# A change to a kernel

A Trainium2 kernel in Tile. Each change is traced through the code before it is run; then its result is given, and at the end why.

## The inputs

From the reference program:

~~~python
D_MODEL = 1024
BATCH = 1
SEQ = 1024
DEPTH = 1
D_MIX = D_MODEL
D_MLSTM = D_MIX // 2
N_MLSTM_HEADS = 4
MLSTM_HEAD_DIM = D_MLSTM // N_MLSTM_HEADS
D_NA = D_MIX - D_MLSTM
N_NA_HEADS = 8
NA_HEAD_DIM = D_NA // N_NA_HEADS
GRID_W = 64
WIN_H_MAX = 8
WIN_W = 16
CHUNK = 128
CONV_W = 3
N_GATE = 4 * N_MLSTM_HEADS
D_FF = 4 * D_MODEL
D_PLE = 256
RMS_EPS = 1e-6
SPLITS = (D_MLSTM, D_MLSTM, D_MLSTM, D_MLSTM, N_GATE, D_NA, D_NA, D_NA)
D_IN_PROJ = sum(SPLITS)
kernel_name = "hybrid_mlstm_natten_block"
_first_inputs = setup_inputs
_narrow_inputs = setup_inputs
~~~

The reference program's inputs, by name, type and shape:

~~~text
x: float32 [1, 1024, 1024]
p: float32 [1, 1, 1024, 256]
norm1_g: float32 [1, 1024]
w_in: float32 [1, 1024, 3600]
conv_w: float32 [1, 3, 1024]
conv_b: float32 [1, 1024]
gate_b: float32 [1, 16]
mlstm_norm_g: float32 [1, 4, 128]
q_norm_g: float32 [1, 8, 64]
k_norm_g: float32 [1, 8, 64]
rpb: float32 [1, 8, 15, 31]
w_out: float32 [1, 1024, 1024]
norm2_g: float32 [1, 1024]
w_ff1: float32 [1, 1024, 4096]
w_ff2: float32 [1, 4096, 1024]
ple_norm_g: float32 [1, 1024]
w_ple_gate: float32 [1, 1024, 1024]
w_ple_up: float32 [1, 256, 1024]
~~~

## The kernel

This version passes the check below. Parts that the changes do not touch are left out, as marked.

~~~python
from contextlib import ExitStack, contextmanager
import numpy as np
import concourse.bacc as _bacc
import concourse.bass as bass
import concourse.tile as tile
from concourse import mybir
from concourse._compat import with_exitstack
from concourse.bass_utils import run_bass_kernel_spmd
F32 = mybir.dt.float32
F32R = mybir.dt.float32r
AF = mybir.ActivationFunctionType
ALU = mybir.AluOpType
PSUM = bass.MemoryType.PSUM
DRAM = bass.MemoryType.DRAM
P = 128
# ... lines 16 to 25 stand in the diff
FF = 4096
NEG = -1.0e30
# ... lines 28 to 39 stand in the diff
    V, S, G, TE = nc.vector, nc.scalar, nc.gpsimd, nc.tensor
    def dump(name, ap):
        if name in dbg:
            nc.sync.dma_start(dbg[name], ap)
    cp = ctx.enter_context(tc.tile_pool(name="cp", bufs=1))
    big = ctx.enter_context(tc.tile_pool(name="big", bufs=1))
    wp_ctx = tc.tile_pool(name="wp", bufs=2)
    wp = wp_ctx.__enter__()
    dr = ctx.enter_context(tc.tile_pool(name="dr", bufs=1, space=DRAM))
    pmm = ctx.enter_context(tc.tile_pool(name="pmm", bufs=3, space=PSUM))
    def utile(name):
        return big.tile([P, T], F32R, tag="u", bufs=16, name=name)
    def utile32(name):
        return big.tile([P, T], F32, tag="u", bufs=16, name=name)
    def htile(name, dt=F32):
        return big.tile([P, T], dt, tag="h", bufs=8, name=name)
    def mmps(name):
        return pmm.tile([P, 512], F32, tag="mm", name=name)
    vec = cp.tile([P, NVEC], F32, name="vec")
    x_raw = {}
    def vcol(off, j):
        return vec[:, off + j : off + j + 1]
    cn = cp.tile([P, NCON], F32, name="cn")
    ident = cn[:, C_ID : C_ID + P]
# ... lines 64 to 67 left out
    S.activation(warm, ones[:, 0:1], AF.Copy)
    mhalf = cp.tile([P, 64], F32, name="mhalf")
    V.memset(mhalf, -0.5)
    qgs = cp.tile([P, 4], F32, name="qgs")
# ... lines 72 to 78 stand in the diff
    zd = [dr.tile([P, FF // 256, T], F32, name=f"zd{i}") for i in range(3)]
# ... lines 80 to 87 stand in the diff
        with ExitStack() as st:
            for n in names:
                st.enter_context(tc.issue_after(mark[n]))
            yield
# ... lines 92 to 106 stand in the diff
    def wview(w, k0, k1, c0, c1):
        return w[k0 * P : k1 * P, c0:c1].rearrange("(k p) n -> p k n", p=P)
    def passes(ahi, alo, bhi, blo):
        return ((ahi, bhi), (ahi, blo), (alo, bhi))
    def sumsq_to_rstd(acc, cols, name):
        n = len(cols)
        ps = mmps(name + "ps")
        for i in range(n):
            TE.matmul(ps[:, i : i + 1], acc[:, i * P : (i + 1) * P], ones[:, 0:1], start=True, stop=True)
        ms = cp.tile([P, KT], F32, tag="ms", name=name + "ms", bufs=2)
        mark["ms"] = V.tensor_scalar(ms[:, :n], ps[:, :n], 1.0 / D, EPS, op0=ALU.mult, op1=ALU.add).ins
        rs = cp.tile([P, KT], F32, tag="rs", name=name + "rs", bufs=2)
        mark["rs"] = G.tensor_tensor(rs[:, :n], ms[:, :n], mhalf[:, :n], op=ALU.pow).ins
        return rs
    def bcast_rstd(rs, cols, name, ps_=None):
# ... lines 122 to 136 stand in the diff
            B[nm, j] = hi, lo
        b11, b12, b21, b22 = h1[:, 0:512], h1[:, 512:], h2[:, 0:512], h2[:, 512:]
        d1, t3, t2, t4 = ta[:, 0:512], ta[:, 512:], tb[:, 0:512], tb[:, 512:]
        if own:
            block("11", b11, g1)
            block("21", b21, g2)
        S.activation(t3, b12, AF.Copy, scale=g1)
        V.scalar_tensor_tensor(t3, b22, g2, t3, op0=ALU.mult, op1=ALU.subtract)
# ... lines 145 to 157 stand in the diff
            mark["ld"] = nc.sync.dma_start(r.rearrange("p (k n) -> p k n", n=P), srcs[f]).ins
            raw.append(r)
        a11, a12, a21, a22 = raw[0][:, 0:512], raw[0][:, 512:], raw[1][:, 0:512], raw[1][:, 512:]
        w = {}
        def put(t_, n, names, x_):
            hi, lo = split(wp, t_, n, "w", f"{nm}_{x_}")
            v = lambda y_: y_.rearrange("p (s k n) -> p s k n", k=4, n=P)
            for i, y_ in enumerate(names):
                w[y_] = v(hi)[:, i], v(lo)[:, i]
        put(raw[0], T, ("11", "12"), "a")
        E_.tensor_tensor(s1, a21, a22, op=ALU.add)
# ... lines 169 to 194 stand in the diff
            p5 = prod("s1", "t1")
            add(c12, c12, p5)
            add(u2, u2, p5)
    nps = [0]
    def ps_mix(pool, tag):
        def ps_(name):
            nps[0] += 1
            return mmps(name) if nps[0] % 8 in (5, 6, 7) else pool.tile([P, 512], F32, tag=tag, name=name)
        return ps_
    uhi, ulo = [], []
    gates = cp.tile([P, KT, 16], F32, name="gates")
# ... lines 206 to 221 stand in the diff
            js = slice(j * P, (j + 1) * P)
            ps = mmps(f"{nm}p{j}")
            for k in range(KT):
                wh, wl = ws[k // 4]
                for i, (a, b) in enumerate(passes(uhi[k][:, js], ulo[k][:, js], wh[:, k % 4], wl[:, k % 4])):
                    mm = TE.matmul(ps[:, :256], a, b, start=k == 0 and i == 0, stop=k == KT - 1 and i == 2)
            mark["tk"] = mm.ins
            t_ = pj.tile([P, 256], F32, tag="B", name=f"{nm}t{j}", bufs=3)
            evac(t_, ps[:, :256], j)
            yield
    def tok_halves(ws, nm, evac):
        pss = [(mmps(f"{nm}p{j}") if j > 4 else m0p.tile([P, 512], F32, tag="m0", name=f"{nm}p{j}"))[:, :256] for j in range(KT)]
        for k in range(KT):
            wh, wl = ws[k // 4]
            for j in range(KT):
                js = slice(j * P, (j + 1) * P)
                ps = pss[j]
                for i, (a, b) in enumerate(passes(uhi[k][:, js], ulo[k][:, js], wh[:, k % 4], wl[:, k % 4])):
                    TE.matmul(ps, a, b, start=k == 0 and i == 0, stop=k == KT - 1 and i == 2)
                if k == KT - 1:
                    evac(pj.tile([P, 256], F32, tag="B", name=f"{nm}t{j}", bufs=3), ps, j)
            yield
# ... lines 244 to 258 stand in the diff
            hi = m0.tile([P, KT, 272], F32R, tag="tmh", name="g0h")
            lo = m0.tile([P, KT, 272], F32R, tag="tml", name="g0l")
            def put(ks, cs, raw):
                S.activation(hi[:, ks, cs], raw, AF.Copy)
                V.tensor_tensor(lo[:, ks, cs], raw, hi[:, ks, cs].bitcast(F32), op=ALU.subtract)
            for k in range(0, KT, 2):
                raw = wp.tile([P, 2, 256], F32, tag="wr", name=f"g0r{k}", bufs=3)
# ... lines 266 to 270 left out
                    raw = wp.tile([P, KT, 16], F32, tag="wr", name="g0rg", bufs=3)
# ... lines 272 to 275 left out
            xr = wp.tile([P, T], F32, tag="wh", name=f"xr{k}")
# ... lines 277 to 283 left out
                sq = wp.tile([P, T], F32, tag="wl", name=f"sq{k}")
# ... lines 285 to 292 left out
            prw = wp.tile([P, T], F32, tag="wr", name=f"praw{k}", bufs=3)
# ... lines 294 to 306 left out
        for e in range(8):
            up = htile(f"up{e}")
            es = slice(e * P, (e + 1) * P)
            for hf in range(2):
                hs = slice(hf * 512, (hf + 1) * 512)
                ps = psq(f"up{e}_{hf}") if e < 4 else m0p.tile([P, 512], F32, tag="m0", name=f"up{e}_{hf}")
                for k in range(2):
                    (wh, wl), (ph, pl) = pu["u", k], pu["p", k]
                    for i, (a, b) in enumerate(passes(wh[:, es], wl[:, es], ph[:, hs], pl[:, hs])):
                        TE.matmul(ps, a, b, start=k == 0 and i == 0, stop=k == 1 and i == 2)
                S.activation(up[:, hs], ps, AF.Copy)
            ups.append(up)
        g0w = g0_weights(load_x)
# ... lines 320 to 326 stand in the diff
            for i, (a, b) in enumerate(passes(uhi[k][:, js], ulo[k][:, js], g0w[0][:, k], g0w[1][:, k])):
                TE.matmul(ps[:, :272], a, b, start=k == 0 and i == 0, stop=k == KT - 1 and i == 2)
        def v_evac(q):
            def evac(t_, ps, j):
                mark["ev"] = S.activation(t_, ps, AF.Copy, scale=rs1[:, j : j + 1]).ins
                nc.sync.dma_start(vd[j * P : (j + 1) * P, q * 256 : (q + 1) * 256], t_)
            return evac
        pss = [m0p.tile([P, 512], F32, tag="m0", name=f"tmp0_{j}") for j in range(5)]
# ... lines 335 to 338 left out
        rs1 = sumsq_to_rstd(acc, range(KT), "n1")
# ... lines 340 to 344 left out
            v_evac(0)(pj.tile([P, 256], F32, tag="B", name=f"v0t{j}", bufs=3), pss[j][:, :256], j)
# ... lines 346 to 348 left out
    def run(it, n=None):
        for i, _ in enumerate(it):
            if n is not None and i == n - 1:
                return
    qk_m, na, B1 = {}, {}, {}
    with tc.tile_pool(name="pq", bufs=1) as pq:
# ... lines 355 to 370 left out
            s1 = pq.tile([P, 512], F32, tag="s1", name=f"s1q_{c}")
# ... lines 372 to 397 left out
        def na_ssq(t):
            sq = na[t]
            pss = mmps(f"ns{t}")
# ... lines 401 to 403 left out
            V.tensor_scalar(ms, pss[:, 0:16], 1.0 / 64, EPS, op0=ALU.mult, op1=ALU.add)
            G.tensor_tensor(ms, ms, mhalf[:, 0:16], op=ALU.pow)
            na[t] = ms
        def na_store(t):
            pst = mmps(f"nt{t}")
            TE.transpose(pst[:16, 0:P], na[t], ident)
            rT = pj.tile([P, 256], F32, tag="B", name=f"nrT{t}", bufs=3)[:16, :P]
# ... lines 411 to 432 stand in the diff
            g5 = gates.rearrange("p c (d t h) -> p d t h c", d=2, t=2)
            lf = sc_[0:P, 0:64].rearrange("p (d h c) -> p d h c", d=2, h=4)
            ab = sc_[0:P, 64:128].rearrange("p (d h c) -> p d h c", d=2, h=4)
            wv_ = sc_[0:P, 128:192].rearrange("p (d h c) -> p d h c", d=2, h=4)
            rc_ = sc_[0:P, 192:256].rearrange("p (d h c) -> p d h c", d=2, h=4)
            for d_ in range(2):
                V.tensor_copy(lf[:, d_], g5[:, d_, 1])
# ... lines 440 to 482 left out
            MP = gk["MP"]
# ... lines 484 to 513 left out
            MT_ = pj.tile([P, 256], F32, tag="B", name="MT_", bufs=3)[:, :P]
# ... lines 515 to 531 left out
        tb = tables()
# ... lines 533 to 562 left out
    y_m = []
# ... lines 564 to 566 left out
    with tc.tile_pool(name="m1", bufs=2) as m1:
# ... lines 568 to 601 left out
            kt = m1.tile([P, 8, P], F32, tag="kt", name=f"kt{h}")
# ... lines 603 to 614 left out
        def mlstm_sweeps(h):
            y, vh, Es, qw, kt = heads.pop(h)
            hh = m1.tile([P, 8, P], F32, tag="hh", name=f"hh{h}", bufs=2)
            ms = m1.tile([P, 8], F32, tag="hms", name=f"hms{h}")
            st = [None, None]
            seen = set()
            for i in range(8):
# ... lines 622 to 627 stand in the diff
                    C = st[d_]
                    col = slice(o + c, o + c + 1)
                    num = m1p.tile([P, 129], F32, tag="num", name=f"num{h}_{d_}_{c}", bufs=2)
                    if i:
                        TE.matmul(num, qw[d_][:, c], C, start=True, stop=False)
                    pe_last = TE.matmul(num, Es[d_][:, c], vh[:, c, 0:129], start=i == 0, stop=True)
# ... lines 634 to 638 left out
                        Cn = m1.tile([P, 129], F32, tag="C", name=f"C{h}_{d_}_{c}", bufs=4)
# ... lines 640 to 651 left out
                    else:
                        V.scalar_tensor_tensor(hh[:, c], num[:, 0:P], den[:, 1:2], hh[:, c], op0=ALU.mult, op1=ALU.add)
                        sq = m1.tile([P, P], F32, tag="hsq", name=f"hsq{h}_{c}", bufs=2)
                        S.activation(sq, hh[:, c], AF.Square, accum_out=ms[:, c : c + 1])
            V.tensor_scalar(ms, ms, 1.0 / P, EPS, op0=ALU.mult, op1=ALU.add)
            rs = m1.tile([P, 8], F32, tag="hrs", name=f"hrs{h}")
            G.tensor_tensor(rs, ms, mhalf[:, 0:8], op=ALU.pow)
            heads[-1 - h] = y, rs, hh
        def mlstm_finish(h):
# ... lines 661 to 674 stand in the diff
        na_ssq(6)
        run(nv0)
        mlstm_front2(0)
# ... lines 678 to 680 left out
        for h in range(4):
# ... lines 682 to 684 left out
            if h < 3:
                mlstm_front2(h + 1)
                run(o0) if h == 0 else run(o1, 5) if h == 1 else run(o1)
            if h < 2:
                mlstm_front(h + 2)
            if h == 1:
# ... lines 691 to 700 stand in the diff
    if dbg.get("stop") == "m1":
# ... lines 702 to 748 stand in the diff
                pv = m2p.tile([P, 4, P], F32, tag="pv", name=f"pv{pr}_{rb}", bufs=1)
                for cb in range(4):
# ... lines 751 to 779 stand in the diff
                        pT = m2.tile([P, 3, P], F32, tag="pT", name=f"pT{pr}_{u}_{s}", bufs=2)
                        if s:
                            V.tensor_copy(pT[: 4 * kw], pt[: 4 * kw])
                        else:
                            S.activation(pT[: 4 * kw], pt[: 4 * kw], AF.Copy)
                        pts.append(pT)
# ... lines 786 to 838 stand in the diff
    ffp_ctx = tc.tile_pool(name="ffp", bufs=5, space=PSUM)
    ffp = ffp_ctx.__enter__()
    ps_ = ps_mix(ffp, "ff")
# ... lines 842 to 851 stand in the diff
            else:
                t_ = utile(f"b{nm}_{j}").rearrange("p (a b) -> p a b", a=2)
# ... lines 854 to 872 stand in the diff
            n = e1 - e0
            for s, f in enumerate(rows):
                nc.sync.dma_start(raw[:, s * n : (s + 1) * n], w_ff2[f * P : (f + 1) * P, e0:e1])
            return raw
        def w2_blocks(i, c):
            wr = wp, "wr", 3
# ... lines 879 to 888 left out
                hl = wp.tile([P, T], F32R, tag="wh", name=f"w2h0_{c}"), wp.tile([P, T], F32R, tag="wl", name=f"w2l0_{c}")
# ... lines 890 to 894 left out
            if i == 1:
                src = sk.pop(c)
            elif i == 2:
                src = w2raw(i, c, (2 * c + 1, 2 * c), 0, 512, *wr)
            else:
                src = w2raw(i, c, (4 * c + 1, 4 * c + 3), 512, D, *wr)
            return split(wp, src, T, "w", f"w2_{i}_{c}")
        def zsplit(raw, hi, lo, src):
            nc.sync.dma_start(raw, src)
            S.activation(hi, raw, AF.Copy)
# ... lines 905 to 911 stand in the diff
            z = zt.pop(c)
            for z_ in z:
                V.scalar_tensor_tensor(z_, z_, 0.0, Rb, op0=ALU.max, op1=ALU.mult)
                S.activation(z_, z_, AF.Square)
            b11, b12, b21, b22 = z[0][:, 0:512], z[0][:, 512:], z[1][:, 0:512], z[1][:, 512:]
# ... lines 917 to 923 stand in the diff
            G.tensor_tensor(t3, b22, b12, op=ALU.subtract)
            G.tensor_tensor(t2, t3, b11, op=ALU.add)
            put(0, 1, t2)
            put(1, 1, t3)
            G.tensor_tensor(b12, b12, b11, op=ALU.subtract)
# ... lines 929 to 953 stand in the diff
            if c == NC_ - 1:
                pre += [ff2_early(1), ff2_early(2)]
            if c:
                finish(c)
    with tc.tile_pool(name="ff2", bufs=2) as ff2:
# ... lines 959 to 961 left out
        def zload(i, c):
            t_ = [ff2.tile([P, T], dt, tag=x_, name=f"{x_}{i}_{c}") for x_, dt in (("zr", F32), ("zh", F32R), ("zl", F32R))]
# ... lines 964 to 1000 left out
        def norm_half(hf, e0=0, e1=8):
            hs = slice(hf * 512, (hf + 1) * 512)
            if e0 == 0:
                acc3[hf] = ff2.tile([P, 512], F32, tag="acc", name=f"acc3_{hf}")
# ... lines 1005 to 1013 left out
                    sq = ff2.tile([P, 512], F32, tag="sq", name=f"sq3_{hf}_{e}")
# ... lines 1015 to 1019 left out
            raw = wp.tile([P, T], F32, tag="wr", name=nm + "r", bufs=3)
# ... lines 1021 to 1041 left out
        op, _ = ff2_sweep(2, 0, ("P2", "P1"), pre, {}, 0)
        op, _ = ff2_sweep(0, 1, ("P3", "P6"), op, {}, 2)
        op, _ = ff2_sweep(1, 3, ("P5", "P7"), op, {}, 1)
# ... lines 1045 to 1047 left out
        _, pe_last = ff2_sweep(3, None, ("P4",), op, between, 4)
# ... lines 1049 to 1070 left out
def _constants():
    i = np.arange(P)
    c = np.zeros((P, NCON), np.float32)
    c[:, C_ID : C_ID + P] = np.eye(P)
    c[:, C_TF : C_TF + P] = i[:, None] <= i[None, :]
    c[:, C_TB : C_TB + P] = i[:, None] >= i[None, :]
    c[:, C_MF : C_MF + P] = np.where(i[:, None] <= i[None, :], 0.0, -NEG)
# ... lines 1078 to 1089 stand in the diff
    a = lambda t: np.asarray(t)
    cols = lambda t: a(t).reshape(-1, P).T
# ... lines 1092 to 1104 stand in the diff
    arrays = _pack(**inputs)
    nc = _bacc.Bacc("TRN2", target_bir_lowering=False, num_devices=1)
    aps = [
        nc.dram_tensor(n, v.shape, mybir.dt.from_np(v.dtype), kind="ExternalInput").ap()
        for n, v in arrays.items()
    ]
    outT = nc.dram_tensor("outT", (D, T), F32, kind="ExternalOutput").ap()
# ... lines 1112 to 1115 left out
~~~

## The check

Each version is built for the chip and then run in the instruction-level simulator with its race detector on. The run must end, and the outputs must be finite and agree with the reference within bounds. A version can fail by a data race, a semaphore race, a deadlock, NaN or inf, wrong values, a read of memory that it has not written, or a refusal by the build. The simulator fills memory that was never written with NaN and refuses most reads of bytes that still belong to an earlier tile. Tile gives a tile its slot at its first write; tiles of one tag take their slots in the order in which the code first writes them, while other ready work may be reordered; a deadlock over slots is found when the kernel is built.

## Change 1, to the kernel above

~~~diff
--- before.py
+++ after.py
@@ -16,10 +16,13 @@
 T = 1024
 D = 1024
 KT = 8
-NFILL = 1
 NB0 = 3
 LAG = 3
 FINI = 2
+NV1 = 2
+PREP0 = (1, 3, 5)
+PREPU = (1, 3, 5)
+FILLU = ((1, 1, 1, 1, 1, 1, 0, 0), (0, 1, 0, 1, 0, 1, 0, 1), (1, 0, 1, 0, 1, 0, 1, 0), (1,) * 8)
 TBC = (1, 2, 3, 4)
 ORD = ('n0', 'm1', 'n1', 'm2', 'n2', 'm3', 'n3', 'm0')
 GMC = (0, 2, 3, 4, 5)
@@ -28,12 +31,12 @@
 EPS = 1e-6
 KC0 = (0, 8, 24, 40)
 KW = (24, 32, 32, 24)
-V_G1, V_G2, V_G3, V_CW, V_CB, V_QG, V_KG = 0, 8, 16, 24, 48, 56, 60
-NVEC = 64
+V_G1, V_G2, V_G3, V_CW, V_CB, V_QG, V_KG, V_NG = 0, 8, 16, 24, 48, 56, 60, 64
+NVEC = 68
 C_ID, C_TF, C_TB, C_MF, C_MB, C_BLK, C_CM = 0, 128, 256, 384, 512, 640, 768
-NCON = 768 + sum(KW)
+NCON = 768 + KW[0] + KW[1]
 @with_exitstack
-def tile_block(ctx, tc, xT, pT, w_in, w_out, w_ff1, w_ff2, w_gate, w_up, vecs, gate_b, ng, rpbp, con,
+def tile_block(ctx, tc, xT, pT, w_in, w_out, w_ff1, w_ff2, w_gate, w_up, vecs, gate_b, rpbp, con,
                outT, dbg=None):
     nc = tc.nc
     dbg = dbg or {}
@@ -72,7 +75,7 @@
     Rb = cp.tile([P, T], F32, name="Rb")
     vd = dr.tile([T, 512], F32, name="vd")
     ogd = dr.tile([T, 512], F32, name="ogd")
-    nvd = dr.tile([T, 512], F32, name="nvd")
+    nvd = dr.tile([4, 64, 4, 4, P], F32, name="nvd")
     qnd = [dr.tile([P, T], F32, name=f"qnd{t}") for t in range(8)]
     upd = [dr.tile([P, T], F32, name=f"upd{e}") for e in range(8)]
     mqd = [dr.tile([P, T], F32, name=f"mqd{t}") for t in range(8)]
@@ -80,8 +83,8 @@
     zd.append(dr.tile([P, FF // 256, 512], F32, name="zd3"))
     Md = dr.tile([P, P], F32, name="Md")
     rnd = [dr.tile([16, P], F32, name=f"rnd{t}") for t in range(8)]
-    tabI = [dr.tile([P, 15 * KW[cb]], F32, name=f"tabI{cb}") for cb in range(4)]
-    tabU = [dr.tile([P, 15 * KW[cb]], F32, name=f"tabU{cb}") for cb in range(4)]
+    tabI = [dr.tile([P, 30 * KW[cb]], F32, name=f"tabI{cb}") for cb in range(2)]
+    tabU = [dr.tile([P, 30 * KW[cb]], F32, name=f"tabU{cb}") for cb in range(2)]
     mark = {}
     @contextmanager
     def after(*names):
@@ -92,15 +95,18 @@
     def split(pool, raw, n, tag, name, bufs=None, act_hi=True, lo_eng=None, hl=None):
         hi, lo = hl or [pool.tile([P, n], F32R, tag=tag + x_, name=name + x_, bufs=bufs) for x_ in "hl"]
         if act_hi:
-            S.activation(hi, raw, AF.Copy)
+            mark["hi"] = S.activation(hi, raw, AF.Copy).ins
         else:
             V.tensor_copy(hi, raw)
         mark["lo"] = (lo_eng or V).tensor_tensor(lo, raw, hi.bitcast(F32), op=ALU.subtract).ins
         return hi, lo
-    def load_w(src, kt, n, name, pool=None, tag="w", act_hi=True, hl=None):
+    def load_w(src, kt, n, name, pool=None, tag="w", act_hi=True, inplace=False):
         pool = pool or wp
-        raw = pool.tile([P, kt * n], F32, tag=tag + "r", name=name + "r", bufs=3)
+        raw = lo = pool.tile([P, kt * n], F32R if inplace else F32, tag=tag + "r", name=name + "r", bufs=3)
+        if inplace:
+            raw = lo.bitcast(F32)
         mark["ld"] = nc.sync.dma_start(raw.rearrange("p (k n) -> p k n", n=n), src).ins
+        hl = (pool.tile([P, kt * n], F32R, tag=tag + "h", name=name + "h"), lo) if inplace else None
         hi, lo = split(pool, raw, kt * n, tag, name, act_hi=act_hi, hl=hl)
         v = lambda t: t.rearrange("p (k n) -> p k n", n=n)
         return v(hi), v(lo)
@@ -122,15 +128,14 @@
         for i0 in range(0, len(cols), 4):
             pr = (ps_ or mmps)(f"{name}R{i0}")
             for i in range(i0, i0 + 4):
-                TE.matmul(pr[:, (i - i0) * P : (i - i0 + 1) * P], rs[:, i : i + 1].broadcast_to([P, P]), ident,
-                          start=True, stop=True)
+                TE.transpose(pr[:, (i - i0) * P : (i - i0 + 1) * P], rs[:, i : i + 1].broadcast_to([P, P]), ident)
             S.activation(Rb[:, cols[i0] * P : (cols[i0] + 4) * P], pr, AF.Copy)
-    def sw_blocks(j, h1, h2, g1, g2, ta, tb, alloc, B, own):
-        def block(nm, src, g):
+    def sw_blocks(j, h1, h2, g1, g2, ta, tb, alloc, B, own, E_=None):
+        def block(nm, src, g, E_=V):
             hi, lo = alloc(nm, j)
             if g is None:
                 S.activation(hi, src, AF.Copy)
-                V.tensor_tensor(lo, src, hi.bitcast(F32), op=ALU.subtract)
+                E_.tensor_tensor(lo, src, hi.bitcast(F32), op=ALU.subtract)
             else:
                 S.activation(hi, src, AF.Copy, scale=g)
                 V.scalar_tensor_tensor(lo, src, g, hi.bitcast(F32), op0=ALU.mult, op1=ALU.subtract)
@@ -145,13 +150,13 @@
         V.scalar_tensor_tensor(t2, b11, g1, t3, op0=ALU.mult, op1=ALU.add)
         if own:
             block("22", b22, g2)
-        block("t2", t2, None)
+        block("t2", t2, None, E_ or V)
         G.tensor_tensor(d1, b12, b11, op=ALU.subtract)
         block("t3", t3, None)
         block("t1", d1, g1)
         V.scalar_tensor_tensor(t4, b21, g2, t2, op0=ALU.mult, op1=ALU.subtract)
-        block("t4", t4, None)
-    def sw_prep(nm, srcs, s1, E_):
+        block("t4", t4, None, E_ or V)
+    def sw_prep(nm, srcs, s1, E_, mid=None):
         raw = []
         for f in range(2):
             r = wp.tile([P, T], F32, tag="wr", name=f"{nm}_{f}r", bufs=3)
@@ -169,26 +174,36 @@
         E_.tensor_tensor(a21, a11, a21, op=ALU.subtract)
         E_.tensor_tensor(a11, s1, a11, op=ALU.subtract)
         E_.tensor_tensor(a12, a12, a11, op=ALU.subtract)
+        if mid:
+            mid()
         put(raw[0], T, ("s2", "s4"), "b")
         put(raw[1], T, ("s3", "22"), "c")
         w["ins"] = mark["lo"]
         put(s1, 512, ("s1",), "d")
         return w
     def sw_prods(nm, w, B, z, part, ps_):
-        def prod(an, bn):
-            ps = ps_(f"{nm}_{an}_{bn}")
-            for j in range(4):
+        pss = {}
+        def prod(an, bn, js=range(4)):
+            ps = pss.get(an)
+            if ps is None:
+                ps = pss[an] = ps_(f"{nm}_{an}_{bn}")
+            elif js[-1] == 3:
+                js = (3,)
+            for j in js:
                 for i, (x_, y_) in enumerate(passes(w[an][0][:, j], w[an][1][:, j], *B[bn, j])):
                     TE.matmul(ps, x_, y_, start=j == 0 and i == 0, stop=j == 3 and i == 2)
             return ps
         def add(o, a, b):
             mark["add"] = V.tensor_tensor(o, a, b, op=ALU.add).ins
         c11, c12, c21, u2 = z[0][:, 0:512], z[0][:, 512:], z[1][:, 0:512], z[1][:, 512:]
-        if part == 0:
+        if part == 2:
+            for an, bn in (("11", "11"), ("12", "21"), ("s2", "t2"), ("s4", "22")):
+                prod(an, bn, range(3))
+        if part != 1:
             S.activation(u2, prod("11", "11"), AF.Copy)
             add(c11, u2, prod("12", "21"))
             add(u2, u2, prod("s2", "t2"))
-        else:
+        if part:
             add(c12, u2, prod("s4", "22"))
             add(u2, u2, prod("s3", "t3"))
             add(c21, u2, prod("22", "t4"))
@@ -206,16 +221,14 @@
     gk = {n: cp.tile([P, 64], F32, name=n) for n in ("aa", "MP", "wpv", "wj", "enm")}
     pj_ctx = tc.tile_pool(name="pj", bufs=2)
     pj = pj_ctx.__enter__()
-    ngb = pj.tile([P, 512], F32, name="ngb", bufs=1)
     gbb = pj.tile([P, 16], F32, name="gbb", bufs=1)
     m0p_ctx = tc.tile_pool(name="m0p", bufs=5, space=PSUM)
     m0p = m0p_ctx.__enter__()
     psq = ps_mix(m0p, "m0")
-    def tok_proj(c0, nm, evac, steps=None, big_w=False):
+    def tok_proj(c0, nm, evac, steps=None, inplace=False):
         ws = []
         for k in (0, 4):
-            hl = [htile(f"{nm}_{k}{x_}", F32R) for x_ in "hl"] if big_w else None
-            ws.append(load_w(wview(w_in, k, k + 4, c0, c0 + 256), 4, 256, f"{nm}_{k}", hl=hl))
+            ws.append(load_w(wview(w_in, k, k + 4, c0, c0 + 256), 4, 256, f"{nm}_{k}", inplace=inplace))
         return (steps or tok_steps)(ws, nm, evac)
     def tok_steps(ws, nm, evac):
         for j in range(KT):
@@ -244,15 +257,16 @@
     def proj_o(q, steps=None):
         cs = slice(q * 256, (q + 1) * 256)
         def evac(t_, ps, j):
-            S.activation(t_, ps, AF.Sigmoid, scale=rs1[:, j : j + 1])
-            V.tensor_tensor(t_, t_, ngb[:, cs], op=ALU.mult)
+            S.activation(t_, ps, AF.Copy, scale=rs1[:, j : j + 1])
             nc.sync.dma_start(ogd[j * P : (j + 1) * P, cs], t_)
         return tok_proj(1536 + q * 256, f"o{q}", evac, steps)
-    def proj_nv(q, big_w=False):
+    def proj_nv(q, inplace=False):
         def evac(t_, ps, j):
             S.activation(t_, ps, AF.Copy, scale=rs1[:, j : j + 1])
-            nc.sync.dma_start(nvd[j * P : (j + 1) * P, q * 256 : (q + 1) * 256], t_)
-        return tok_proj(3088 + q * 256, f"nv{q}", evac, big_w=big_w)
+            r = 2 * (j % 2)
+            nc.sync.dma_start(nvd[r : r + 2, :, 2 * q : 2 * q + 2, j // 2].rearrange("r c p e -> (r c) p e"),
+                              t_.rearrange("t (p e) -> t p e", e=P))
+        return tok_proj(3088 + q * 256, f"nv{q}", evac, inplace=inplace)
     with tc.tile_pool(name="m0", bufs=2) as m0:
         acc = wp.tile([P, T], F32, tag="wl", name="acc")
         def g0_weights(interleave):
@@ -320,7 +334,6 @@
         for e in range(8):
             nc.gpsimd.dma_start(upd[e], ups[e])
         nc.sync.dma_start(cn, con)
-        nc.sync.dma_start(ngb, ng.broadcast_to([P, 512]))
         nc.sync.dma_start(gbb, gate_b.broadcast_to([P, 16]))
         def g0_mm(ps, k, j):
             js = slice(j * P, (j + 1) * P)
@@ -411,22 +424,25 @@
             V.tensor_copy(rT, pst[:16, 0:P])
             nc.sync.dma_start(rnd[t], rT)
         def tables():
-            for cb in range(4):
+            for cb in range(2):
                 kw = KW[cb]
-                tu = pj.tile([P, 480], F32, tag="tu", name=f"tu{cb}", bufs=1)[:, : 15 * kw].rearrange("p (a b) -> p a b", b=kw)
-                G.memset(tu[:, 0, 0:1], 0.0)
-                co = C_CM + sum(KW[:cb])
-                c_off = KC0[cb] - 16 * cb + 8
-                for h in range(8):
-                    src = bass.AP(rpbp.tensor, rpbp.offset + h * 15 * 47 + c_off, [[1, 16], [47, 15], [1, kw]])
-                    nc.sync.dma_start(tu[h * 16 : (h + 1) * 16], src)
+                tu = pq.tile([P, 960], F32, tag="tu", name=f"tu{cb}", bufs=1)[:, : 30 * kw].rearrange("p (a s b) -> p a s b", s=2, b=kw)
+                G.memset(tu[:, 0, 0, 0:1], 0.0)
+                co = C_CM + cb * KW[0]
+                for i, b in enumerate((cb, 3 - cb)):
+                    c_off = KC0[b] - 16 * b + 8
+                    for h in range(8):
+                        src = bass.AP(rpbp.tensor, rpbp.offset + h * 15 * 47 + c_off, [[1, 16], [47, 15], [1, kw]])
+                        p0 = i * 64 + h // 2 * 16
+                        nc.sync.dma_start(tu[p0 : p0 + 16, :, h % 2], src)
+                    yield
+                tf = tu.rearrange("p a s b -> p (a s) b")
+                V.tensor_tensor(tf, tf, cn[:, None, co : co + kw].broadcast_to([P, 30, kw]), op=ALU.add)
+                nc.gpsimd.dma_start(tabU[cb], tu.rearrange("p a s b -> p (a s b)"))
                 yield
-                V.tensor_tensor(tu, tu, cn[:, None, co : co + kw].broadcast_to([P, 15, kw]), op=ALU.add)
-                nc.gpsimd.dma_start(tabU[cb], tu.rearrange("p a b -> p (a b)"))
-                yield
-                V.memset(tu[:, 0:3], NEG)
-                V.memset(tu[:, 11:15], NEG)
-                nc.gpsimd.dma_start(tabI[cb], tu.rearrange("p a b -> p (a b)"))
+                V.memset(tf[:, 0:6], NEG)
+                V.memset(tf[:, 22:30], NEG)
+                nc.gpsimd.dma_start(tabI[cb], tu.rearrange("p a s b -> p (a s b)"))
                 yield
         def gate_math():
             sc_ = htile("gsc")
@@ -622,6 +638,8 @@
                 if i == FINI and h:
                     with tc.issue_after(pe_last.ins), tc.issue_after(dve_last.ins):
                         mlstm_finish(h - 1)
+                if h == 3 and i in PREP0:
+                    next(pre)
                 for d_ in range(2):
                     o = d_ * 32 + h * 8
                     c = 7 - i if d_ else i
@@ -661,14 +679,64 @@
             y, rs, hh = heads.pop(-1 - h)
             ogs = m1.tile([P, 8, P], F32, tag="ogs", name=f"ogs{h}", bufs=1)
             nc.sync.dma_start(ogs, ogd[:, h * P : (h + 1) * P].rearrange("(c p) e -> p c e", p=P))
+            S.activation(ogs, ogs, AF.Sigmoid)
             for g in range(2):
                 pt = m1p.tile([P, 4, P], F32, tag="t", name=f"py{h}_{g}")
                 for c in range(4 * g, 4 * g + 4):
                     V.scalar_tensor_tensor(hh[:, c], hh[:, c], rs[:, c : c + 1], ogs[:, c], op0=ALU.mult, op1=ALU.mult)
                     TE.transpose(pt[:, c - 4 * g], hh[:, c], ident)
-                S.activation(y[:, g * 512 : (g + 1) * 512], pt.rearrange("p c l -> p (c l)"), AF.Copy)
+                S.activation(y[:, g * 512 : (g + 1) * 512], pt.rearrange("p c l -> p (c l)"), AF.Copy, scale=vcol(V_NG, h))
             y_m.append(y)
             dump(f"y{h}", y)
+        nat = {}
+        def unit_order(t_, rb):
+            v = t_.rearrange("p (b r c i) -> p b c r i", b=2, r=8, c=4)[:, rb]
+            return v[:, :, ::-1, ::-1]
+        uo = lambda t_: t_.rearrange("p c (r i) -> p c r i", i=16)
+        def natten_prep(pr, tl):
+            kr, qr = (tl("raw", f"{x_}r{pr}") for x_ in "kq")
+            def normed(t, raw):
+                rb_ = tl("nrn", f"nr{t // 2}{t % 2}")
+                nc.sync.dma_start(rb_, rnd[t].rearrange("(h c) l -> h (c l)", h=2)[:, None, :].broadcast_to([2, 64, T]))
+                gcol = vcol(V_KG, pr) if t % 2 else qgs[:, pr : pr + 1]
+                V.scalar_tensor_tensor(raw, raw, gcol, rb_, op0=ALU.mult, op1=ALU.mult)
+            for t, raw in ((2 * pr + 1, kr), (2 * pr, qr)):
+                nc.sync.dma_start(raw, qnd[t])
+            yield
+            hp = (slice(0, 64), slice(64, 128))
+            def put(d_, src):
+                nc.gpsimd.dma_start(d_, src)
+            normed(2 * pr + 1, kr)
+            kh = tl("kh", f"kh{pr}")
+            S.activation(kh, kr, AF.Copy)
+            kl = tl("kl", f"kl{pr}")
+            V.tensor_tensor(kl, kr, kh.bitcast(F32), op=ALU.subtract)
+            kk = [tl("kq", f"kk{pr}_{s}") for s in range(2)]
+            for s in range(2):
+                put(kk[s][hp[s]], kh[hp[s]])
+                put(kk[s][hp[1 - s]], kl[hp[s]])
+            yield
+            normed(2 * pr, qr)
+            qh = tl("qh", f"qh{pr}")
+            ql = tl("ql", f"ql{pr}")
+            for rb in range(2):
+                qh_ = uo(qh.rearrange("p (c l) -> p c l", l=P)[:, rb * 4 : rb * 4 + 4])
+                V.tensor_copy(qh_, unit_order(qr, rb))
+                V.tensor_tensor(uo(ql[rb]), unit_order(qr, rb), qh_.bitcast(F32), op=ALU.subtract)
+            qq = [tl("kq", f"qq{pr}_{s}") for s in range(2)]
+            for s in range(2):
+                put(qq[s][0:64], qh[hp[s]])
+                put(qq[s][64:128], qh[hp[s]])
+            nat[pr] = kk, qq, ql
+            yield
+        def m1tile(kind, name):
+            if kind in ("raw", "nrn"):
+                return htile(name)
+            if kind in ("kq", "kl"):
+                return htile(name, F32R)
+            t_ = wp.tile([P, T], F32R, tag="wr" if kind == "ql" else "wl", name=name, bufs=3 if kind == "ql" else None)
+            return [t_.rearrange("p (b c l) -> p b c l", b=2, l=P)[:, rb] for rb in range(2)] if kind == "ql" else t_
+        pre = natten_prep(0, m1tile)
         mlstm_front(0)
         nv0 = proj_nv(0)
         run(nv0, 4)
@@ -691,10 +759,10 @@
                 for t in todo:
                     na_store(t)
             if h == 2:
+                nv1 = proj_nv(1)
                 na_store(6)
                 na_store(7)
-        nv1 = proj_nv(1, True)
-        run(nv1, 2)
+        run(nv1, NV1)
         with after("tk"):
             mlstm_finish(3)
     m1p_ctx.__exit__(None, None, None)
@@ -702,47 +770,16 @@
         return
     yhi, ylo = [], []
     with tc.tile_pool(name="m2", bufs=2) as m2, tc.tile_pool(name="m2p", bufs=2, space=PSUM) as m2p:
-        for h in range(4):
-            a, b = utile(f"yh{h}"), utile(f"yl{h}")
-            S.activation(a, y_m[h], AF.Copy)
-            V.tensor_tensor(b, y_m[h], a.bitcast(F32), op=ALU.subtract)
-            yhi.append(a)
-            ylo.append(b)
-        nv3 = nvd.rearrange("(r c) e -> r c e", c=64)
         def load_vw(pr):
             vw = m2.tile([P, 4, 4, P], F32, tag="vw", name=f"vw{pr}")
             for cb in range(4):
-                kw = KW[cb]
-                for rc in range(4):
-                    nc.sync.dma_start(vw[0 : 4 * kw, rc, cb, :],
-                                      nv3[rc * 4 : rc * 4 + 4, KC0[cb] : KC0[cb] + kw, pr * P : (pr + 1) * P])
+                nc.sync.dma_start(vw[0 : 4 * KW[cb], cb], nvd[:, KC0[cb] : KC0[cb] + KW[cb], pr])
             return vw
-        def unit_order(t_, rb):
-            v = t_.rearrange("p (b r c i) -> p b c r i", b=2, r=8, c=4)[:, rb]
-            return v[:, :, ::-1, ::-1]
-        hres = []
-        pv_last = [None]
-        TQ = (nc.sync, nc.gpsimd)
-        def natten_pair(pr):
-            vw = load_vw(pr)
-            qr = m2.tile([P, T], F32, tag="nraw", name=f"qr{pr}")
-            kr = m2.tile([P, T], F32, tag="nraw", name=f"kr{pr}")
-            for t, raw in ((2 * pr, qr), (2 * pr + 1, kr)):
-                nc.sync.dma_start(raw, qnd[t])
-                rb_ = m2.tile([P, T], F32, tag="nrn", name=f"nrb{t}", bufs=1)
-                nc.sync.dma_start(rb_, rnd[t].rearrange("(h c) l -> h (c l)", h=2)[:, None, :].broadcast_to([2, 64, T]))
-                gcol = vcol(V_KG, pr) if t % 2 else qgs[:, pr : pr + 1]
-                V.scalar_tensor_tensor(raw, raw, gcol, rb_, op0=ALU.mult, op1=ALU.mult)
-            kh = m2.tile([P, T], F32R, tag="kh", name=f"kh{pr}", bufs=1)
-            kl = m2.tile([P, T], F32R, tag="kl", name=f"kl{pr}", bufs=1)
-            qh = m2.tile([P, 8, P], F32R, tag="qh", name=f"qh{pr}", bufs=1)
-            ql = m2.tile([P, 8, P], F32R, tag="ql", name=f"ql{pr}", bufs=1)
-            S.activation(kh, kr, AF.Copy)
-            V.tensor_tensor(kl, kr, kh.bitcast(F32), op=ALU.subtract)
-            uo = lambda t_, rb: t_[:, rb * 4 : rb * 4 + 4].rearrange("p c (r i) -> p c r i", i=16)
-            for rb in range(2):
-                V.tensor_copy(uo(qh, rb), unit_order(qr, rb))
-                V.tensor_tensor(uo(ql, rb), unit_order(qr, rb), uo(qh, rb).bitcast(F32), op=ALU.subtract)
+        hres = {}
+        CQ = (nc.sync, nc.sync)
+        def natten_units(pr, hook):
+            vw = vws.pop(pr)
+            kk, qq, ql = nat.pop(pr)
             ya, yb = utile(f"yh{4 + pr}"), utile(f"yl{4 + pr}")
             g3 = lambda t_: t_.rearrange("p (r c) -> p r c", c=64)
             for rb in range(2):
@@ -751,29 +788,33 @@
                     kw = KW[cb]
                     n = 12 * kw
                     u = rb * 4 + cb
-                    tab = m2.tile([P, 2, 384], F32, tag="tab", name=f"tab{pr}_{u}", bufs=3)
+                    tab = m2.tile([P, 12, 2, 32], F32, tag="tab", name=f"tab{pr}_{u}", bufs=3)
+                    tab = tab.rearrange("p a s b -> p (a s b)")[:, : 2 * n]
                     io, bo = (0, 64) if rb == 0 else (64, 0)
                     r_0, a0, dead = (4, 0, 8) if rb == 0 else (0, 4, 0)
-                    for tb, p0, r0, c0, nr in ((tabI[cb], io, 0, 0, 12), (tabU[cb], bo, r_0, a0, 8)):
-                        for s in range(2):
-                            src = bass.AP(tb.tensor, tb.offset + (2 * pr + s) * 16 * 15 * kw + r0 * kw,
-                                          [[kw, 4], [15 * kw, 16], [1, nr * kw]])
-                            TQ[s].dma_start(tab[p0 : p0 + 64, s, c0 * kw : (c0 + nr) * kw], src)
-                    G.memset(tab[bo : bo + 64, :, dead * kw : (dead + 4) * kw], NEG)
+                    k0 = (64 if cb > 1 else 0) + 16 * pr
+                    for q_, tb, p0, r0, c0, nr in ((nc.sync, tabI, io, 0, 0, 12), (nc.gpsimd, tabU, bo, r_0, a0, 8)):
+                        tb = tb[min(cb, 3 - cb)]
+                        src = bass.AP(tb.tensor, tb.offset + k0 * 30 * kw + r0 * 2 * kw,
+                                      [[2 * kw, 4], [30 * kw, 16], [1, nr * 2 * kw]])
+                        q_.dma_start(tab[p0 : p0 + 64, c0 * 2 * kw : (c0 + nr) * 2 * kw], src)
+                    G.memset(tab[bo : bo + 64, dead * 2 * kw : (dead + 4) * 2 * kw], NEG)
+                    tab = tab.rearrange("p (a s b) -> p s a b", s=2, b=kw)
                     pts = []
                     for s in range(2):
                         hp = slice(64 * s, 64 * s + 64)
                         sc = m2p.tile([P, 12, kw], F32, tag="sc", name=f"sc{pr}_{u}_{s}")
                         ks = (slice(None), slice(rb * 4, rb * 4 + 12), slice(KC0[cb], KC0[cb] + kw))
-                        for i, (a, b) in enumerate(passes(qh[hp, u], ql[hp, u], g3(kh[hp])[ks], g3(kl[hp])[ks])):
-                            TE.matmul(sc, a, b, start=i == 0, stop=i == 2)
-                        pb = tab[:, s]
+                        TE.matmul(sc, qq[s][:, u * P : (u + 1) * P], g3(kk[s])[ks], start=True, stop=False)
+                        TE.matmul(sc, ql[rb][hp, cb], g3(kk[s][hp])[ks], start=False, stop=True)
+                        pc = m2.tile([P, 384], F32, tag="pc", name=f"pc{pr}_{u}_{s}", bufs=4)
+                        pb = pc[:, :n]
                         st = m2.tile([P, 4], F32, tag="st", name=f"st{pr}_{u}_{s}", bufs=4)
-                        V.tensor_tensor_reduce(pb[:, :n], sc.rearrange("p a b -> p (a b)"), tab[:, s, :n], -1.0, -NEG,
+                        V.tensor_tensor_reduce(pb, sc.rearrange("p a b -> p (a b)"), tab[:, s], -1.0, -NEG,
                                                ALU.add, ALU.min, st[:, 0:1])
-                        S.activation(pb[:, :n], pb[:, :n], AF.Exp, scale=-1.0, bias=st[:, 0:1], accum_out=st[:, 1:2])
+                        S.activation(pb, pb, AF.Exp, scale=-1.0, bias=st[:, 0:1], accum_out=st[:, 1:2])
                         V.reciprocal(st[:, 2:3], st[:, 1:2])
-                        V.tensor_scalar(pb[:, :n], pb[:, :n], st[:, 2:3], 1.0, op0=ALU.mult, op1=ALU.mult)
+                        V.tensor_scalar(pb, pb, st[:, 2:3], 1.0, op0=ALU.mult, op1=ALU.mult)
                         pt = m2p.tile([P, 3, P], F32, tag="pt", name=f"pt{pr}_{u}_{s}")
                         for j in range(3):
                             TE.transpose(pt[: 4 * kw, j], pb[:, j * 4 * kw : (j + 1) * 4 * kw], ident)
@@ -786,53 +827,67 @@
                     for j in range(3):
                         for s in range(2):
                             e0 = s * 64
-                            pv_last[0] = TE.matmul(pv[64 * s : 64 * s + 64, cb], vw[: 4 * kw, rb + j, cb, e0 : e0 + 64], pts[s][: 4 * kw, j],
+                            TE.matmul(pv[64 * s : 64 * s + 64, cb], vw[: 4 * kw, cb, rb + j, e0 : e0 + 64], pts[s][: 4 * kw, j],
                                       start=j == 0, stop=j == 2)
+                    hook(u)
                 pv4 = pv.rearrange("p c (r i) -> p c r i", i=16)
                 S.activation(unit_order(ya, rb), pv4, AF.Copy)
                 V.tensor_tensor(unit_order(yb, rb), pv4, unit_order(ya, rb).bitcast(F32), op=ALU.subtract)
             yhi.append(ya)
             ylo.append(yb)
             dump(f"yb{pr}", ya.bitcast(F32))
-        def out_proj(k0, k1):
-            nk = k1 - k0
-            for e0 in range(0, 8, 2):
-                wh, wl = load_w(wview(w_out, k0, k1, e0 * P, (e0 + 2) * P), nk, 2 * P, f"wo{k0}_{e0}")
-                for e in (e0, e0 + 1):
-                    hres.append(htile(f"h{e}"))
-                    nc.sync.dma_start(hres[e], xT[e * P : (e + 1) * P, :])
-                    ec = slice((e - e0) * P, (e - e0 + 1) * P)
-                    for half in range(2):
-                        out_part(e, half, k0, wh[:, :, ec], wl[:, :, ec], mmps)
-        def out_part(e, half, k0, wh, wl, ps_):
-            nk = wh.shape[1]
+        def out_part(e, half, ks, wh, wl, ps_):
             hs = slice(half * 512, (half + 1) * 512)
-            ps = ps_(f"op{k0}_{e}_{half}")
-            for k in range(nk):
-                for i, (a, b) in enumerate(passes(wh[:, k], wl[:, k], yhi[k0 + k][:, hs], ylo[k0 + k][:, hs])):
-                    TE.matmul(ps, a, b, start=k == 0 and i == 0, stop=k == nk - 1 and i == 2)
+            ps = ps_(f"op{ks[0]}_{e}_{half}")
+            for n, k in enumerate(ks):
+                for i, (a, b) in enumerate(passes(wh[:, n], wl[:, n], yhi[k][:, hs], ylo[k][:, hs])):
+                    TE.matmul(ps, a, b, start=n == 0 and i == 0, stop=n == len(ks) - 1 and i == 2)
             V.tensor_tensor(hres[e][:, hs], hres[e][:, hs], ps, op=ALU.add)
-        def out_w(j, k0, k1):
-            nk = k1 - k0
-            raw = wp.tile([P, 2, nk, P], F32, tag="wr", name=f"wo{k0}_{j}r", bufs=3)
-            for s in range(2):
-                e = j + 4 * s
-                nc.sync.dma_start(raw[:, s], wview(w_out, k0, k1, e * P, (e + 1) * P))
-            wh, wl = split(wp, raw.rearrange("p s k n -> p (s k n)"), 2 * nk * P, "w", f"wo{k0}_{j}")
-            v = lambda t_: t_.rearrange("p (s k n) -> p s k n", s=2, n=P)
-            return v(wh), v(wl)
-        def out_pair(j, k0, w, ps_):
-            for s in range(2):
+        def out_w(es, ks):
+            return load_w(wview(w_out, ks[0], ks[-1] + 1, es[0] * P, (es[-1] + 1) * P), len(ks), len(es) * P, f"wo{ks[0]}_{es[0]}")
+        def out_res(e):
+            hres[e] = htile(f"h{e}")
+            nc.sync.dma_start(hres[e], xT[e * P : (e + 1) * P, :])
+        def out_proj(es, ks, ps_, w=None):
+            for e in es:
+                if e not in hres:
+                    out_res(e)
+            w = w or out_w(es, ks)
+            for n, e in enumerate(es):
                 for half in range(2):
-                    out_part(j + 4 * s, half, k0, w[0][:, s], w[1][:, s], ps_)
-        natten_pair(0)
-        run(nv1)
-        natten_pair(1)
-        natten_pair(2)
-        out_proj(0, 4)
-        natten_pair(3)
-        for j in range(NFILL):
-            out_pair(j, 4, out_w(j, 4, 7), mmps)
+                    out_part(e, half, ks, w[0][:, :, n * P : (n + 1) * P], w[1][:, :, n * P : (n + 1) * P], ps_)
+                    yield
+        def chain(*its):
+            for it in its:
+                yield from it
+        def m2tile(kind, name):
+            if kind == "ql":
+                return [m2.tile([P, 4, P], F32R, tag="ql", name=f"{name}_{rb}", bufs=2) for rb in range(2)]
+            pr = int(name[2])
+            if kind == "kq" and pr in (1, 2):
+                return (utile if pr == 1 else lambda n: htile(n, F32R))(name)
+            return m2.tile([P, T], F32 if kind in ("raw", "nrn") else F32R, tag="kh" if kind in ("qh", "kl") else kind, name=name, bufs={"raw": 2, "kq": 4}.get(kind, 1))
+        vws = {0: load_vw(0)}
+        for h in range(4):
+            a, b = utile(f"yh{h}"), utile(f"yl{h}")
+            S.activation(a, y_m[h], AF.Copy)
+            V.tensor_tensor(b, y_m[h], a.bitcast(F32), op=ALU.subtract)
+            yhi.append(a)
+            ylo.append(b)
+        fills = [(nv1, 8)] + [(out_proj((e, e + 1), range(0, 4), mmps), 4) for e in (0, 2)]
+        fills += [(out_proj((e, e + 1), range(4, 7), mmps), 4) for e in (0, 2)]
+        fills = chain(*(it for it, _ in fills))
+        for pr in range(4):
+            pre = natten_prep(pr + 1, m2tile) if pr < 3 else None
+            def hook(u):
+                if pr < 3 and u in PREPU:
+                    next(pre)
+                    if u == PREPU[-1]:
+                        vws[pr + 1] = load_vw(pr + 1)
+                for _ in range(FILLU[pr][u]):
+                    next(fills, None)
+            natten_units(pr, hook)
+        run(fills)
     pj_ctx.__exit__(None, None, None)
     NC_ = FF // 256
     NB = 17
@@ -842,10 +897,11 @@
     with tc.tile_pool(name="ff1", bufs=1) as ff1:
         B = {}
         acc2 = utile32("acc2")
-        def sq_acc(acc, src, name):
-            sq = utile32(name)
-            S.activation(sq, src, AF.Square)
-            G.tensor_tensor(acc, acc, sq, op=ALU.add)
+        sqs = []
+        def sq_acc(acc, src):
+            sqs.append(sqs[-2] if len(sqs) > 1 else utile32(f"sq2_{len(sqs)}"))
+            S.activation(sqs[-1], src, AF.Square)
+            G.tensor_tensor(acc, acc, sqs[-1], op=ALU.add)
         def b_alloc(nm, j):
             if len(B) < NB:
                 t_ = ff1.tile([P, 2, 512], F32R, tag="b", bufs=NB, name=f"b{nm}_{j}")
@@ -854,19 +910,22 @@
             return t_[:, 0], t_[:, 1]
         def blocks(j):
             h1, h2 = hres[j], hres[j + 4]
-            sw_blocks(j, h1, h2, vcol(V_G2, j), vcol(V_G2, j + 4), utile32(f"ta{j}_"), utile32(f"tb{j}_"), b_alloc, B, True)
-            for i, t_ in enumerate((h1, h2)):
-                if j == 0 and i == 0:
-                    S.activation(acc2, t_, AF.Square)
+            tmp = utile32 if j > 1 else lambda n: wp.tile([P, T], F32, tag="wr", name=n, bufs=3)
+            sw_blocks(j, h1, h2, vcol(V_G2, j), vcol(V_G2, j + 4), tmp(f"ta{j}_"), tmp(f"tb{j}_"), b_alloc, B, True, G if j < 3 else V)
+        def squares(ks):
+            for k in ks:
+                if k == 0:
+                    S.activation(acc2, hres[k], AF.Square)
                 else:
-                    sq_acc(acc2, t_, f"sq2_{j}_{i}")
-        def prep(c):
+                    sq_acc(acc2, hres[k])
+        def prep(c, mid=None):
             s1 = ff1.tile([P, 512], F32, tag="s1", name=f"s1_{c}")
             return sw_prep(f"w1_{c}", [wview(w_ff1, 0, 8, (2 * c + f) * P, (2 * c + f + 1) * P) for f in range(2)],
-                           s1, V if c == 0 else G)
+                           s1, V if c < 2 else G, mid)
         def ff2_early(c):
             return zsplit(utile32(f"zr2_{c}"), utile(f"zh2_{c}"), utile(f"zl2_{c}"), zd[2][:, c]), w2_blocks(2, c)
         zt = {}
+        PQ = nc.sync
         sk, dv = {}, []
         def w2raw(i, c, rows, e0, e1, pool, tag, bufs):
             raw = pool.tile([P, T], F32, tag=tag, name=f"w2r{i}_{c}", bufs=bufs)
@@ -905,7 +964,7 @@
             dv.append(V.tensor_tensor(lo, raw, hi.bitcast(F32), op=ALU.subtract).ins)
             return hi, lo
         def products(c, w, part):
-            if part == 0:
+            if part != 1:
                 zt[c] = utile32(f"z{c}_0"), utile32(f"z{c}_1")
             sw_prods(f"p{c}", w, B, zt[c], part, ps_)
         def finish(c):
@@ -917,7 +976,7 @@
             tz = utile32(f"tz{c}")
             t3, t2 = tz[:, 0:512], tz[:, 512:]
             def put(i, s, src):
-                nc.scalar.dma_start(zd[i][:, c, s * 512 : (s + 1) * 512], src)
+                (PQ if (i, s) in ((0, 1), (1, 1), (1, 0), (3, 0)) else nc.scalar).dma_start(zd[i][:, c, s * 512 : (s + 1) * 512], src)
             put(2, 1, b11)
             put(2, 0, b21)
             put(0, 0, b22)
@@ -929,25 +988,41 @@
             put(1, 0, b12)
             G.tensor_tensor(b21, b21, t2, op=ALU.subtract)
             put(3, 0, b21)
-        wo = out_w(0, 7 if NFILL else 4, 8)
-        for j in range(4):
-            out_pair(j, 7 if j < NFILL else 4, wo, ps_)
-            if j < 3:
-                wo = out_w(j + 1, 7 if j + 1 < NFILL else 4, 8)
-            else:
-                w = prep(0)
-            blocks(j)
+        run(out_proj(range(4), (7,), ps_))
+        w4, w5 = (out_w((e,), range(8)) for e in (4, 5))
+        run(out_proj((4,), range(8), ps_, w4))
+        blocks(0)
+        run(out_proj((5,), range(8), ps_, w5))
+        w4 = out_w((6, 7), range(4))
+        w5 = out_w((6, 7), range(4, 8))
+        run(out_proj((6, 7), range(4), ps_, w4))
+        blocks(1)
+        last = out_proj((6, 7), range(4, 8), ps_, w5)
+        run(last, 2)
+        squares((0, 4))
+        blocks(2)
+        run(last, 2)
+        w = prep(0)
+        squares((1, 5))
+        blocks(3)
+        squares((2, 6))
+        with after("hi"):
+            squares((3, 7))
         for e in range(8):
             dump(f"h1_{e}", hres[e])
         for c in range(NC_):
-            products(c, w, 0)
+            if c:
+                products(c, w, 0)
+            else:
+                products(0, w, 2)
             if c == NC_ - 1:
                 pre = [ff2_early(0)]
             if c == 1:
                 bcast_rstd(rs2, range(KT), "n2")
                 finish(0)
-            products(c, w, 1)
-            if c == 0:
+            if c:
+                products(c, w, 1)
+            else:
                 rs2 = sumsq_to_rstd(acc2, range(KT), "n2")
             if c + 1 < NC_:
                 w = prep(c + 1)
@@ -1078,12 +1153,13 @@
     c[:, C_MB : C_MB + P] = np.where(i[:, None] >= i[None, :], 0.0, -NEG)
     c[:, C_BLK : C_BLK + P] = i[:, None] // 64 == i[None, :] // 64
     o = C_CM
-    for cb in range(4):
+    for b in range(2):
+        cb = np.where(i < 64, b, 3 - b)
         col = 16 * cb + 15 - i % 16
         start = np.clip(col - 8, 0, 48)[:, None]
-        kc = KC0[cb] + np.arange(KW[cb])[None, :]
-        c[:, o : o + KW[cb]] = np.where((kc >= start) & (kc < start + 16), 0.0, NEG)
-        o += KW[cb]
+        kc = np.array(KC0)[cb][:, None] + np.arange(KW[b])[None, :]
+        c[:, o : o + KW[b]] = np.where((kc >= start) & (kc < start + 16), 0.0, NEG)
+        o += KW[b]
     return c
 def _pack(x, p, norm1_g, w_in, conv_w, conv_b, gate_b, mlstm_norm_g, q_norm_g, k_norm_g, rpb,
           w_out, norm2_g, w_ff1, w_ff2, ple_norm_g, w_ple_gate, w_ple_up):
@@ -1092,13 +1168,12 @@
     vecs = np.concatenate(
         [cols(norm1_g), cols(norm2_g), cols(ple_norm_g),
          a(conv_w)[0].reshape(3, 8, P).transpose(2, 1, 0).reshape(P, 24),
-         cols(conv_b), cols(q_norm_g), cols(k_norm_g)], axis=1)
+         cols(conv_b), cols(q_norm_g), cols(k_norm_g), cols(mlstm_norm_g)], axis=1)
     C = np.ascontiguousarray
     return {
         "xT": C(a(x)[0].T), "pT": C(a(p)[0, 0].T), "w_in": C(a(w_in)[0]), "w_out": C(a(w_out)[0]),
         "w_ff1": C(a(w_ff1)[0]), "w_ff2": C(a(w_ff2)[0]), "w_gate": C(a(w_ple_gate)[0]),
         "w_up": C(a(w_ple_up)[0]), "vecs": C(vecs), "gate_b": C(a(gate_b).reshape(1, 16)),
-        "ng": C(a(mlstm_norm_g).reshape(1, 512)),
         "rpbp": C(np.pad(a(rpb)[0], ((0, 0), (0, 0), (8, 8)))), "con": _constants(),
     }
 def kernel(**inputs):
~~~

### Trace

**Step 1, hunks in order.**
- Constants: NV1, PREP0, PREPU and FILLU are new. `V_NG` widens `vecs` to 68 columns. NCON keeps two column masks.
- `nvd` becomes [4,64,4,4,P]. `tabI` and `tabU` become two tables each, 30*kw wide.
- `split` records `mark["hi"]`. `load_w` gets `inplace`.
- `bcast_rstd` uses a transpose. `sw_blocks`, `sw_prep` and `sw_prods` get an engine choice, a `mid` hook and a part 2.
- `tok_proj`, `proj_o` and `proj_nv`: `ngb` is removed, the Sigmoid moves to `mlstm_finish`, and the `nvd` layout changes.
- `tables` pairs column blocks and moves `tu` into pool `pq`.
- `mlstm_sweeps` advances `pre` at i = 1, 3, 5 of h = 3.
- `natten_prep`, `m1tile` and `m2tile` are new; they use tags h, u, wl, wr, kh, kq, ql, raw and nrn.
- `natten_units` uses stacked 128-row operands, `pc` tiles and interleaved fills.
- ff1: output projection, `squares` and `sq_acc` are reordered; some DMAs move to sync.
- Host: the masks are paired, and `ng` goes into `vecs`.

**Step 2, norm gain.** Before: `sigmoid(...) * ng`, per feature on the free axis. Now `S.activation(ogs, ogs, AF.Sigmoid)` followed, after the transpose, by `scale=vcol(V_NG, h)`. After the transpose, feature e of head h is partition e. `cols(mlstm_norm_g)` is [128,4] and lands at columns 64 to 67, within NVEC = 68. The values agree.

**Step 3, `nvd`.** Token tile j holds image rows 2j and 2j+1. For j = 0: r = 0, group 0. For j = 3: r = 2, group 1, rows 6 and 7, which are 4*1+2 and 4*1+3. For j = 7: r = 2, group 3, rows 14 and 15. The reader takes `nvd[:, KC0[cb] : ..., pr]`, i.e. (r, c) on 4*kw partitions and (group, e) free, matching `vw[: 4 * kw, cb, rb + j, ...]`. Are pairs 2 and 3 written before they are loaded? `run(nv1, 2)` takes j = 0, 1; FILLU[0] takes six more by u = 5; `load_vw(2)` comes at pr = 1, u = 5. That is in order.

**Step 4, tables.** Block b sits at partitions 64*i + 16*(h//2), with i = 0 for b = 0, 1 and i = 1 for b = 3, 2. The reader uses `tb[min(cb, 3 - cb)]` and `k0 = (64 if cb>1 else 0) + 16*pr`. For cb = 3, pr = 2: table 0, partition 96, heads 4 and 5. The widths pair up as 24/24 and 32/32. The host mask uses `np.where(i < 64, b, 3 - b)`, the same pairing. `co` is C_CM or C_CM + 24, and NCON covers 56 mask columns. In `tab`, 2n = 24*kw is at most 768, the tile's width. Rows 0..7 or 4..11 are loaded and the dead four are set to NEG, so every column is written.

**Step 5, reduce operand shape.** `tab[:, s]` is [P,12,kw] strided, while `pb` and `sc` are flat [P,n]. Element counts agree. Whether the builder demands equal ranks here is not shown, so this stays an open risk.

**Step 6, score product.** `kk[0]` holds kh in 0:64 and kl in 64:128; `kk[1]` holds kl in 0:64 and kh in 64:128. `qq[s]` holds qh of head s in both halves. The first matmul gives qh·kh + qh·kl; the second uses `kk[s][hp]`, which is kh, giving ql·kh. These are the three passes as before. The copies have float32r destinations; the Trainium skill's DMA page says such a destination always casts and that a cast needs the GpSimd queue. `nc.gpsimd.dma_start(d_, src)` meets that.

**Step 7, wp slots for pair 0.** `nv1 = proj_nv(1)` leaves `inplace` False, so its two lo tiles fill both wl slots until the j = 7 matmuls, and `kh0` (tag wl) is written earlier in the code. Is that a cycle? The nv1 matmuls need only their weights, `uhi`/`ulo`, mm banks and B tiles, none of which depends on `kh0` in the printed lines. They are ready work and may move ahead. This costs overlap, and no cycle shows.

**Step 8, h slots.** Tags kr, qr, nr, kl, kk, qq of pair 0 use h. Peak for later pairs: four pair-2 kq tiles plus hres 0..3 make 8 of 8; hres 4..7 come in ff1, after pair 2. Where `y` lives is in left-out lines. No cycle follows from what is printed.

**Step 9, m2 slots for pair 1.** `natten_prep(1, m2tile)` runs in the hook of pair 0. The first call at u = 1 writes `kr1` and `qr1`, tag raw, bufs 2. The second, at u = 3, writes `nr01` (tag nrn, 1 buffer), then:
`kh = tl("kh", ...)`, `S.activation(kh, kr, AF.Copy)`, `kl = tl("kl", ...)`, `V.tensor_tensor(kl, kr, kh.bitcast(F32), op=ALU.subtract)`.
`m2tile` picks `tag="kh" if kind in ("qh", "kl") else kind`. Kind "kh" gives tag "kh"; kind "kl" also gives tag "kh"; "qh" too. The count is `{"raw": 2, "kq": 4}.get(kind, 1)`, so 1 for all three.
The tag therefore has one slot. `kh1` takes it at the activation. `kl1` needs that slot at its first write, the subtract. The slot is free only when all accessors of `kh1` are done, and those include this same subtract, which reads `kh`, and also the later `put(kk[s][hp[s]], kh[hp[s]])`.

**Step 10, can reordering help?** The subtract both reads `kh1` and first-writes `kl1`, so no order of other work separates them. Could `kl` get another tile? The special branches in `m2tile` cover only "ql" and "kq". Pair 0 escapes because `m1tile` puts kl in h and kh in wl. Pairs 1, 2 and 3 all meet it. Sharing between `kl` and `qh` alone would be harmless, since kl is drained by the copies before qh is written; sharing with `kh` is not.

**Step 11, the rest.** `sw_prods` part 2 opens four banks with j = 0..2, then finishes each with `js = (3,)`; products "s3" onwards run all four j. Each group has its own bank and its start at j = 0. `sq_acc` reuses two tiles alternately after the first two, with tracked dependencies. `squares` covers all eight k before `sumsq_to_rstd(acc2, ...)`. Nothing there comes earlier than step 9.

**Step 12, weighing.** The single-slot tag in step 9 makes one instruction wait for its own completion, on every schedule. The slot allocator should find it while building. The shape question in step 5 is only possible. The forecast is a slot deadlock.

Verdict before the run: it deadlocks (chance of passing: 5 in 100).

### Result

The version deadlocked.

~~~text
DeadlockException: Deadlock detected!
Tile kl1_4709 (needed by I-4710, InstTensorTensor from kernel.py::713) is waiting for a slot of tag 'kh' of pool 'm2' (bufs=1); all of that tag's slots are held by kh1_4707.
Tile kr2_5070 (needed by I-5072, InstDMACopy from kernel.py::704) is waiting for a slot of tag 'raw' of pool 'm2' (bufs=2); all of that tag's slots are held by kr1_4564, qr1_4565.
Tile nr20_5288 (needed by I-5289, InstDMACopy from kernel.py::700) is waiting for a slot of tag 'nrn' of pool 'm2' (bufs=1); all of that tag's slots are held by nr21_5178.
Tile tab1_3_5138 (needed by I-5140, InstDMACopy from kernel.py::800) is waiting for a slot of tag 'tab' of pool 'm2' (bufs=3); all of that tag's slots are held by tab1_0_4990, tab1_1_5030, tab1_2_5098.
Tile wo4_2h_6109 (needed by I-6111, InstActivation from kernel.py::98) is waiting for a slot of tag 'wh' of pool 'wp' (bufs=2); all of that tag's slots are held by wo0_2h_5468, wo4_0h_5896.
Tile vw3_5750 (needed by I-5751, InstDMACopy from kernel.py::776) is waiting for a slot of tag 'vw' of pool 'm2' (bufs=2); all of that tag's slots are held by vw1_4872, vw2_5304.
Tile wo0_5r_6341 (needed by I-6342, InstDMACopy from kernel.py::108) is waiting for a slot of tag 'wr' of pool 'wp' (bufs=3); all of that tag's slots are held by wo0_4r_6335, wo4_2r_6107, wo7_0r_6289.
Tile op0_3_1_5795 (needed by I-5796, InstMatmult from kernel.py::844) is waiting for a slot of tag 'mm' of pool 'pmm' (bufs=3); all of that tag's slots are held by op0_2_0_5472, op0_2_1_5570, op0_3_0_5680.
If the tiles on a line above must be live at the same time, raise bufs= for their tag or give some of them another tag.
  line 1187, in kernel: with tile.TileContext(nc) as tc:
~~~

## Trying a fix

Step 9 found this: the message's kl1_4709, first written by I-4710, waits for the one slot of tag 'kh' in m2, held by kh1_4707, which I-4710 also reads. Giving `kl` a slot of tag "kq" separates them for pairs 1, 2 and 3 without another buffer.

~~~diff
--- before.py
+++ after.py
@@ -867,5 +867,6 @@
             if kind == "kq" and pr in (1, 2):
                 return (utile if pr == 1 else lambda n: htile(n, F32R))(name)
-            return m2.tile([P, T], F32 if kind in ("raw", "nrn") else F32R, tag="kh" if kind in ("qh", "kl") else kind, name=name, bufs={"raw": 2, "kq": 4}.get(kind, 1))
+            tag = {"qh": "kh", "kl": "kq"}.get(kind, kind)
+            return m2.tile([P, T], F32 if kind in ("raw", "nrn") else F32R, tag=tag, name=name, bufs={"raw": 2, "kq": 4}.get(tag, 1))
         vws = {0: load_vw(0)}
         for h in range(4):
~~~

`kh` and `kl` now hold different slots, and m2 grows by nothing. Pairs 1 and 2 keep their copies in u and h. Pair 3 writes five kq tiles into four slots, but `kl3` is drained by the copies into `kk` before the last `qq` tile needs its slot. `qh` still follows a drained `kh`. The remaining risk is a later slot wait, a space total resting on left-out lines, or wrong values that the deadlock hid. Chance of passing: 83 in 100.

The patched version passed the check.

The run confirms that one slot shared by `kh` and `kl` was the fault and that no other slot wait, space shortage or wrong value shows in the check; the patched version was not run on a chip. The patch cures the fault and keeps the change. In pair 3 the fifth "kq" tile waits until the copies out of `kl3` are done.

## Why change 1 failed

The deciding rule is Tile's: a tile takes its slot at its first write, as the check states, and holds it until all its accessors finish. On a tag with one slot, an instruction that reads the holder cannot also be the first write of the next tile.

Before the change, `kh`, `kl`, `qh` and `ql` each had a tag of its own with `bufs=1`, so the split's subtract read one slot and wrote another.

On a chip. The build stops while the instructions are being ordered, so no program exists and nothing reaches a chip.

The trace in hindsight. Step 9 decided it, and step 10 rightly found that no reordering separates the two accesses.

Step 9 has one false name: it says the second call "writes `nr01`". With t = 3, `nr{t // 2}{t % 2}` gives `nr11`. The cause does not depend on it.

Step 5's doubt about the strided `tab[:, s]` beside flat `pb` is settled for build and simulator, since the patched version keeps those lines and passed. Steps 7 and 8 found no cycle on "wl" or "h", although the holder of `y` rested on left-out lines. The patched version leaves `m1tile` as it stood and passed, which bears both steps out.

To carry over. When a change routes several kinds of tile through one tag-choosing function, list for each tag the kinds and its `bufs`. Then look for a first write that finds every slot of its tag held by tiles that the same instruction, or work that must follow it, still uses. A hi/lo split whose two tiles share a one-slot tag is the plainest case.
